# A change to a kernel

A Trainium2 kernel in raw Bass. Each change is traced through the code before it is run; then its result is given, and at the end why.

## The inputs

From the reference program:

~~~python
D_MODEL = 2048
BATCH = 1
SEQ = 256
DEPTH = 2
HEAD_DIM = 128
N_HEADS_A = D_MODEL // HEAD_DIM
N_KV_A = 4
ROT_DIM = HEAD_DIM // 4
IDX_HEADS = 16
IDX_DIM = 64
IDX_ROT = IDX_DIM // 4
TOPK_MAX = 256
N_HEADS_B = D_MODEL // HEAD_DIM
N_KV_B = 4
BLOCK_Q = 128
PLE_DIM = 256
ROPE_THETA = 500000.0
LN_EPS = 1e-5
N_A_LAYERS = DEPTH // 2
N_B_LAYERS = DEPTH - N_A_LAYERS
ALPHA = (2.0 * DEPTH) ** 0.25
BETA = (8.0 * DEPTH) ** -0.25
WIDTH_A = N_HEADS_A * HEAD_DIM
KVW_A = N_KV_A * HEAD_DIM
SPLITS_A = tuple(int(c) for c in np.cumsum([WIDTH_A, KVW_A, KVW_A, WIDTH_A, IDX_HEADS * IDX_DIM, IDX_DIM]))
COLS_A = WIDTH_A + 2 * KVW_A + WIDTH_A + IDX_HEADS * IDX_DIM + IDX_DIM + IDX_HEADS
WIDTH_B = N_HEADS_B * HEAD_DIM
KVW_B = N_KV_B * HEAD_DIM
DEPTH_2 = 1
MIX_WIDTH = D_MODEL
MLA_WIDTH = D_MODEL // 2
HGRN_WIDTH = MIX_WIDTH - MLA_WIDTH
MLA_HEADS = 8
MLA_V_DIM = MLA_WIDTH // MLA_HEADS
MLA_NOPE_DIM = 128
MLA_ROPE_DIM = 64
MLA_Q_RANK = D_MODEL // 4
N_MOD = 6
def setup_inputs(seed=0):
    out = dict(first_inputs(seed))
    for name, value in second_inputs(seed + 1).items():
        if name != "x":
            out[name + "_2"] = value
    return out
def setup_inputs(seed=0):
    import zlib
    import numpy as np
    out = dict(_drawn_inputs(seed))
    spreads = {}
    factors = {'b_mod_2': 3.718,
     'post_mix_g_2': 4.153,
     'pre_mlp_g_2': 4.052,
     'post_mlp_g_2': 4.531,
     'q_norm_g_2': 8.0,
     'kv_norm_g_2': 8.0,
     'hgrn_norm_g_2': 18.612,
     'hgrn_lb_logits_fwd_2': 4.75,
     'hgrn_lb_logits_bwd_2': 4.359}
    for name, (base, spread) in spreads.items():
        noise = np.random.default_rng([zlib.crc32(name.encode()), seed]).standard_normal(out[name].shape)
        drawn = base * np.exp(spread * noise) if base else spread * noise
        out[name] = __import__('jax').numpy.asarray(drawn.astype(out[name].dtype))
    for name, factor in factors.items():
        out[name] = (out[name] * factor).astype(out[name].dtype)
    return out
~~~

## The kernel

This version passes the check below. Parts that the changes do not touch are left out, as marked.

~~~python
from collections import defaultdict, namedtuple
from contextlib import ExitStack
import concourse.bass as bass
from concourse import mybir
F32 = mybir.dt.float32
F32R = mybir.dt.float32r
I32 = mybir.dt.int32
U8 = mybir.dt.uint8
ACT = mybir.ActivationFunctionType
ALU = mybir.AluOpType
AXX = mybir.AxisListType.X
P = 128
RB = 2
T = RB * P
D = 2048
# ... lines 16 to 19 left out
GROUP = NH // NKV
# ... lines 21 to 25 left out
LN_EPS, RMS_EPS = 1e-5, 1e-6
# ... lines 27 to 66 left out
    for n, (name, units, mods, kq, width) in enumerate(STAGES):
# ... lines 68 to 81 left out
PLAN = plan()
def raw_plan():
    at, slots, counts, before = 0, [], [], []
    last, n = [-1] * 4, [0] * 4
    for st in PLAN.values():
        places = range(3 if st.name in THREE_RAW else 4)
        for _ in range(4 * st.units + sum(st.mods)):
# ... lines 89 to 95 left out
    return slots, counts, before, sorted((last[k], k) for k in range(4))
RAW_SLOT, RAW_COUNT, RAW_BEFORE, RAW_LAST = raw_plan()
def quarter_at(st, u, j):
    return st.q0[u] + j + LEAD[st.mods[u]][j]
def slot(st, u, j):
    return (st.r0[u] + j) % RING
# ... lines 102 to 106 left out
class Lane:
# ... lines 108 to 110 left out
    def at(self, key="step"):
        return self.base.get(key, 0) + self.n[key]
    def did(self, ins):
        ins.then_inc(self.step, 1)
        self.n["step"] += 1
    def sync(self):
        self.eng.wait_ge(self.step, self.at())
    def link(self, ins):
        self.did(ins)
        self.sync()
    def loop(self, count, per, body, first=0):
# ... lines 122 to 152 left out
def crossed(x, half, flip=False):
    (plane, _), d = x.ap[1], 0
# ... lines 155 to 157 left out
def build(nc, d, out):
    ctx = ExitStack()
    with ctx:
# ... lines 161 to 163 left out
        def _(eng):
            sync_program(nc, eng, m, d, out)
        @block.gpsimd
        def _(eng):
            pool_program(nc, eng, m, d)
        @block.scalar
        def _(eng):
            scalar_program(nc, eng, m, d)
        @block.vector
        def _(eng):
            vector_program(nc, eng, m, d)
        @block.tensor
        def _(eng):
            tensor_program(nc, eng, m, d)
def memory(nc, ctx, d, out):
# ... lines 179 to 183 left out
    def sem(name):
        return ctx.enter_context(nc.semaphore(name))
    arena = nc.alloc_sbuf_tensor("arena", [P, WORDS], F32)
    base = nc.lookup_mloc(arena).addr
    def at(name, word, shape, dt=F32):
# ... lines 189 to 203 left out
    m.hi, m.lo = sb("w_high", [P, RING, 2048], F32R), sb("w_low", [P, RING, 2048], F32R)
    m.xh, m.xl = sb("x_high", [P, KT, T], F32R), sb("x_low", [P, KT, T], F32R)
    m.const = sb("const", [P, NCONST])
    m.ident, m.ones = m.const[:, C_IDENT:C_IDENT + P], m.const[:, C_ONES:C_ONES + P]
# ... lines 208 to 214 left out
    m.st = sb("stats", [P, RB, 4, 6])
    m.mv = sb("mean_var", [P, 2 * RB, 2])
    m.rstd = sb("rstd", [P, 2 * RB])
    m.msq = sb("mean_square", [P, 2 * RB])
    m.x_sq = sb("x_square_sums", [P, RB, 4])
    m.dummy = sb("credit_word", [P, 1])
    m.res = at("residual", 0, [P, RB, D])
# ... lines 222 to 299 left out
    m.mix = at("mix", 4096, [P, RB, D])
    m.x_ga = at("x_row_gate", 8192, [P, D])
    m.x_pg = at("x_row_post", 10240, [P, D])
    m.x_g1 = at("x_row_gain", 12288, [P, D])
    m.x_sc = at("x_row_scale", 14336, [P, D])
    m.x_sh = at("x_row_shift", 16384, [P, D])
# ... lines 306 to 318 left out
    m.s_raw_used = sem("raw_used")
    m.s_w_high = sem("w_high")
    m.s_w_used = sem("w_used")
    m.s_x_high_ready = sem("x_high_ready")
    m.s_x_low_ready = sem("x_low_ready")
    m.s_y_ready = sem("y_ready")
# ... lines 325 to 341 left out
    m.s_mod_stored = sem("mod_stored")
    m.s_pool_step = sem("pool_step")
    m.s_act_step = sem("act_step")
    m.s_dve_step = sem("dve_step")
# ... lines 346 to 351 stand in the diff
    m.s_ple_free = sem("ple_free")
    m.s_x4_ready = sem("x4_ready")
    m.s_mlp_done = sem("mlp_done")
    m.s_res2_landed = sem("res2_landed")
# ... lines 356 to 436 left out
    m.s_x_sq = sem("x_squares")
    m.s_x_added = sem("x_added")
# ... lines 439 to 448 left out
    m.s_h_oc = sem("h_oc")
    m.s_h_ms1 = sem("h_ms1")
    m.s_h_std = sem("h_std")
    m.s_g_free = [sem(f"product_free_{b}") for b in range(2)]
# ... lines 453 to 458 stand in the diff
        turn(i)
    tail(n - 1)
def rows(ap, n):
# ... lines 462 to 468 left out
def sync_program(nc, sp, m, d, out):
    lane = Lane(sp, m.s_pe_step)
    def load_quarter(st, u, j, src):
        at = quarter_at(st, u, j)
        if RAW_BEFORE[at] >= 0:
            sp.wait_ge(m.s_raw_used, RAW_BEFORE[at] + 5)
        k = RAW_SLOT[at]
        sp.dma_start(m.raw[:, k, 0:st.kq * st.width], src).then_inc(m.s_landed[k], 16)
    def load_tile(at, src):
        sp.wait_ge(m.s_raw_used, RAW_BEFORE[at] + 5)
        k = RAW_SLOT[at]
        sp.dma_start(m.raw[:, k, :], src).then_inc(m.s_landed[k], 16)
    def load_unit(name, u, after=()):
        st = PLAN[name]
# ... lines 483 to 489 left out
    def gemm(name, before_tail=None, next_too=True, after=()):
        st = PLAN[name]
        def turn(i):
            load_unit(name, 2 * i + 1, after)
            load_unit(name, 2 * i + 2, after)
# ... lines 495 to 577 left out
    mlp = PLAN["mlp"]
# ... lines 579 to 590 left out
    lane = Lane(pool, m.s_pool_step)
# ... lines 592 to 612 left out
    for rb in range(RB):
# ... lines 614 to 622 left out
def scalar_program(nc, act, m, d):
    lane = Lane(act, m.s_act_step)
    def high(st, u, js=range(4), aside=None):
# ... lines 626 to 633 left out
    def high_unit(name, u, js=range(4), aside=None):
        high(PLAN[name], u, js, aside)
# ... lines 636 to 643 left out
    def gemm(name, take, next_too=True, late=0, aside=None):
        st = PLAN[name]
        def by(u):
            return aside and (lambda j: aside(4 * u + j + 4 - RING))
        def turn(i):
            high_unit(name, 2 * i + 1, aside=by(2 * i))
            take(st, i, 0)
            high_unit(name, 2 * i + 2, aside=by(2 * i + 1))
            take(st, i, 1)
# ... lines 653 to 664 left out
    def keep(tile, col, func=ACT.Copy):
        def take(st, i, k):
            src = product(st, i, k)
            act.activation(tile[:, :, bass.ds(col + st.width * (2 * i + k), st.width)], src, func).then_inc(m.s_g_free[k], 1)
# ... lines 669 to 671 left out
    def high_columns(k0, uses):
        for q in range(uses):
            n = lane.n["T"]
            act.wait_ge(m.s_t_full[n % 2], n // 2 + 1)
# ... lines 676 to 684 stand in the diff
        high_unit("a_idx", 0, [c])
    mod_bias(0, MODS_FIRST)
    act.wait_ge(m.s_cond_landed, 16)
    act.activation(m.cond[:], m.cond[:], ACT.Silu).then_inc(m.s_cond_ready, 1)
# ... lines 689 to 693 left out
    def index_aside(b):
        if b == KEYS_AT:
            act.wait_ge(m.s_a_ktp, 1)
            act.activation(m.a_ikt[:], m.u[:, 1, 0:T], ACT.Copy).then_inc(m.s_a_k_copied, 1)
# ... lines 698 to 703 left out
        if 0 <= t < IDX_PAIRS:
            act.wait_ge(m.s_a_iqt, t + 1)
            act.activation(m.a_iqt[:, t % 2], m.t[:, 0, 0:T], ACT.Copy).then_inc(m.s_a_iqc, 1)
# ... lines 707 to 713 left out
    def a_scores_aside(b):
# ... lines 715 to 725 left out
        if 0 <= t < PAIRS:
            act.wait_ge(m.s_a_qtp, t + 1)
            act.activation(m.a_qt[:, t % 2], m.t[:, 0, :], ACT.Copy).then_inc(m.s_a_qtc, 1)
# ... lines 729 to 734 left out
    def group_high(c, transposed, done):
        act.wait_ge(transposed, c + 1)
        act.activation(m.xh[:, GROUP * c:GROUP * c + GROUP, :].rearrange("p (a k) t -> p a (k t)", a=2), m.pairs[c % 2][:], ACT.Copy).then_inc(done, 1)
    def probs_copied(c):
        for n in range(3):
# ... lines 740 to 743 left out
            act.activation(m.a_pt[c % 2][:, n], m.g[:, i % 4, :], ACT.Copy).then_inc(m.s_a_ptc, 1)
# ... lines 745 to 748 left out
    probs_copied(3)
    group_high(1, m.s_a_ogt, m.s_a_xh)
    group_high(2, m.s_a_ogt, m.s_a_xh)
    group_high(3, m.s_a_ogt, m.s_a_xh)
# ... lines 753 to 759 stand in the diff
            act.activation(m.ple_s[:, k], src, ACT.Sigmoid).then_inc(m.s_g_free[k], 1)
        gemm(name_ple, gate, late=2)
    def arriving(name):
        high_columns(0, 4)
        high_unit(name, 0, [3])
        high_columns(8, 4)
# ... lines 766 to 774 left out
    def scores_aside(b):
        if b == B_KEYS_AT:
            act.wait_ge(m.s_b_k_t, 1)
            act.activation(m.b_kt[:].rearrange("p (a k) t -> p a (k t)", a=2), m.t[:], ACT.Copy).then_inc(m.s_b_k_copied, 1)
        t = b - B_DOTS_AT
        if 0 <= t < PAIRS:
            act.wait_ge(m.s_b_z, t + 1)
            for hh, bank in enumerate((m.t[:, 1], m.u[:, 1])):
# ... lines 783 to 785 left out
                act.activation(m.b_z11[:, h:h + HD], bank[:, T:384], ACT.Copy, scale=HD ** -0.5).then_inc(m.s_b_zc, 1)
# ... lines 787 to 817 left out
    group_high(1, m.s_b_ogt, m.s_b_xh)
    weights(3)
    group_high(2, m.s_b_ogt, m.s_b_xh)
    group_high(3, m.s_b_ogt, m.s_b_xh)
# ... lines 822 to 828 stand in the diff
        keep(m.pf, 0, ACT.Sigmoid)(st, i, k)
        if (i, k) == (1, 0):
            act.wait_ge(m.s_h_lb, 2)
            act.activation(m.h_l0[:, :, 0], m.h_l0[:, :, 0], ACT.Sigmoid).then_inc(m.s_h_lbs, 1)
    gemm("c_f", forget, late=1)
    high_unit("c_hq", 0, [3])
# ... lines 835 to 847 left out
    def log_f_high(h):
# ... lines 849 to 853 left out
        act.activation(m.h_lfh[:], lf, ACT.Copy).then_inc(m.s_h_lfh, 1)
# ... lines 855 to 861 left out
    def heads_slot(n):
# ... lines 863 to 882 left out
        if p >= 0 and s == 5:
# ... lines 884 to 886 left out
            for rb in range(RB):
                squares = m.h_kt[:, 1, P * rb:P * rb + P] if p == HH - 1 else m.pf[:, rb, HD * p:HD * p + HD]
                act.activation(squares, bank[:, P * rb:P * rb + P], ACT.Square, accum_out=m.h_ms[:, rb, p:p + 1]).then_inc(m.s_h_sq, 1)
    def by_rows(name, first, tile, func, col, slots, ahead):
        st, done = PLAN[name], first
        for u in range(st.units):
            for j in range(4):
                for rb in range(RB):
                    if j == 3:
                        if rb == 0:
                            act.wait_ge(m.s_r_done, done + u + 1)
                        else:
                            act.wait_ge(m.s_w_used, 4 * (st.g0 + u) + 8)
                        act.activation(tile[:, rb, col + st.width * u:col + st.width * (u + 1)], m.g[:, rb, 0:st.width], func).then_inc(m.s_r_free[rb], 1)
                    slots(8 * (done + u) + 2 * j + rb)
                ahead(u, j)
    def ahead_of(name):
        st = PLAN[name]
        def ahead(u, j):
            if j == 0:
                high_unit(name, u, [3])
            elif u + 1 < st.units:
                high_unit(name, u + 1, [j - 1])
            else:
                high_unit(st.next, 0, [j - 1])
        return ahead
    log_f_high(0)
    by_rows("c_hi", 0, m.pv, ACT.Copy, 0, heads_slot, ahead_of("c_hi"))
# ... lines 915 to 921 stand in the diff
        act.wait_ge(m.s_m_pmt, q + 1)
        act.activation(m.xh[:, 2 * q:2 * q + 2, :], bank.rearrange("p (k t) -> p k t", k=2), ACT.Copy).then_inc(m.s_m_pmh, 1)
    uq, ukv = PLAN["uq"], PLAN["ukv"]
    def h_std(heads, n):
        act.wait_ge(m.s_h_ms1, n)
        act.activation(m.h_r[:, :, heads], m.h_ms[:, :, heads], ACT.Sqrt).then_inc(m.s_h_std, 1)
# ... lines 928 to 930 left out
    for j in range(4):
        act.wait_ge(m.s_w_used, 4 * uq.g0 + 4 + j + 1)
        act.activation(m.mq[:, :, 2 * j:2 * j + 2, 0:NOPE + ROPE],
                       m.g[:, 2 * (j % 2):2 * (j % 2) + 2, 0:384].rearrange("p r (h e) -> p r h e", h=2), ACT.Copy).then_inc(m.s_g_free[j % 2], 1)
# ... lines 935 to 942 left out
    for j in range(4):
        act.wait_ge(m.s_w_used, 4 * ukv.g0 + 4 + j + 1)
        act.activation(m.mkv[:, :, 512 * j:512 * j + 512], m.g[:, 2 * (j % 2):2 * (j % 2) + 2, :], ACT.Copy).then_inc(m.s_g_free[j % 2], 1)
# ... lines 946 to 950 left out
    def mla_slot(n):
# ... lines 952 to 967 left out
        if 0 <= h < MH and odd:
# ... lines 969 to 971 left out
            for rb in range(RB):
                act.activation(m.m_lg[:, rb], m.t[:, 1, T * rb:T * rb + T], ACT.Exp, scale=mscale, bias=m.m_nm[:, h % 2, rb:rb + 1],
                               accum_out=m.m_sum[:, h % 2, rb:rb + 1]).then_inc(m.s_m_p, 1)
    oh, om = PLAN["c_oh"], PLAN["c_om"]
    for b in range(8):
        u, j = divmod(b, 4)
        for rb in range(RB):
            mla_slot(2 * b + rb)
        if b % 2:
            k = (b // 2) % 2
            act.wait_ge(m.s_w_used, 4 * (oh.g0 + u) + 4 + j + 1)
            act.activation(m.mix[:, :, 512 * (b // 2):512 * (b // 2) + 512], m.g[:, 2 * k:2 * k + 2, :], ACT.Copy).then_inc(m.s_g_free[k], 1)
        st, v = (oh, b + 3) if b + 3 < 8 else (om, b - 5)
# ... lines 985 to 990 left out
    high(om, 1, [0])
    mla_slot(20)
    high(om, 1, [1, 2, 3])
    act.wait_ge(m.s_cond_landed, 32)
# ... lines 995 to 1009 stand in the diff
    def squares(q, k):
        act.wait_ge(m.s_w_used, 4 * (mlp.g0 + 8 * q + k) + 8)
        lane.did(act.activation(m.ur[:, k % 2], m.g[:, 2 * (k % 2):2 * (k % 2) + 2, :], ACT.Relu))
        act.wait_ge(m.s_act_step, lane.at())
        act.activation(m.ur[:, k % 2], m.ur[:, k % 2], ACT.Square).then_inc(m.s_g_free[k % 2], 1)
    def u_high(q, k):
        for half in range(2):
            b = (mlp_t0 + half) % 2
            act.wait_ge(m.s_t_full[b], (mlp_t0 + half) // 2 + 4 * q + k + 1)
            act.activation(m.uh[:, 4 * k + 2 * half:4 * k + 2 * half + 2, :], m.t[:, b, :].rearrange("p (k t) -> p k t", k=2), ACT.Copy)\
               .then_inc(m.s_x_high_ready, 1)
    mlp_t0 = lane.n["T"]
    def quarter(q, last):
        for k in range(8):
# ... lines 1024 to 1031 left out
            if last and k == 4:
                mod_store(3, MODS_MIXER, MODS_LAST)
            if 1 <= k <= 3:
                u_high(q, k - 1)
            if k < 7 or not last:
# ... lines 1037 to 1043 stand in the diff
    def low(st, u, js=range(4), aside=None):
        n = st.kq * st.width
        for j in js:
            at = quarter_at(st, u, j)
            dve.wait_ge(m.s_w_high, 4 * (st.g0 + u) + j + 1)
            r = slot(st, u, j)
            dve.tensor_tensor(m.lo[:, r, 0:n], m.raw[:, RAW_SLOT[at], 0:n], m.hi[:, r, 0:n].bitcast(F32), ALU.subtract).then_inc(m.s_raw_used, 1)
# ... lines 1051 to 1055 left out
    def low_unit(name, u, js=range(4), aside=None):
        low(PLAN[name], u, js, aside)
    def mod_tile(tile, at):
        dve.wait_ge(m.s_landed[RAW_SLOT[at]], 16 * RAW_COUNT[at])
        w = m.raw[:, RAW_SLOT[at], :]
        stt(w, w, 1.0, m.cond[:], ALU.mult, ALU.mult, accum_out=m.modc[:, tile:tile + 1]).then_inc(m.s_raw_used, 1)
    def mod_rows(part, first, last):
# ... lines 1063 to 1066 left out
        dve.tensor_tensor(m.modr[0:n, :], m.u[0:n, 0, 0:P], m.brow[0:n, :], ALU.add).then_inc(m.s_mod_row, 1)
    def product_done(st, i, k):
        dve.wait_ge(m.s_w_used, 4 * (st.g0 + 2 * i + k) + 8)
    def gemm(name, take=None, next_too=True, late=0, aside=None):
        st = PLAN[name]
# ... lines 1072 to 1076 left out
        def turn(i):
            low_unit(name, 2 * i + 1, aside=by(2 * i))
            after(i, 0)
            low_unit(name, 2 * i + 2, aside=by(2 * i + 1))
            after(i, 1)
# ... lines 1082 to 1090 left out
    def low_columns(k0, uses):
        for q in range(uses):
            n = lane.n["T"]
            dve.wait_ge(m.s_x_high_ready, lane.n["xh"] + 1)
            k = slice(k0 + 2 * q, k0 + 2 * q + 2)
            dve.tensor_tensor(m.xl[:, k, :], m.t[:, n % 2, :].rearrange("p (k t) -> p k t", k=2), m.xh[:, k, :].bitcast(F32), ALU.subtract)\
               .then_inc(m.s_t_free[n % 2], 1)
            lane.n["T"] += 1
            lane.n["xh"] += 1
    def products_kept(name):
        st = PLAN[name]
        used = st.s0 + PRODUCTS.get(name, st.units)
        for b in range(2):
            dve.wait_ge(m.s_g_free[b], used // 2 + 1)
    def rope(x, heads, half, rates, rb, tmp, out=None):
        out = x if out is None else out
        view = [m.cs[:, c, rb, rates:rates + half].unsqueeze(1).unsqueeze(1).broadcast_to((P, heads, 2, half)) for c in range(2)]
        halves = x.rearrange("p h (a e) -> p h a e", a=2)
        by = [tmp[:, c, 0:heads * 2 * half].rearrange("p (h a e) -> p h a e", h=heads, a=2) for c in range(2)]
        for c in range(2):
            lane.did(dve.tensor_tensor(by[c], halves, view[c], ALU.mult))
# ... lines 1112 to 1120 stand in the diff
        lane.sync()
    def mean_square():
# ... lines 1123 to 1128 stand in the diff
        for c in range(4):
            normalise(c)
            if c in (0, 3):
                low_unit(following, 0, [3 if c else 2])
            low_columns(4 * c, 2)
    for c in range(4):
        k = slice(4 * c, 4 * c + 4)
        dve.wait_ge(m.s_x_high_ready, c + 1)
        dve.tensor_tensor(m.xl[:, k, :], m.x0t[:, k, :], m.xh[:, k, :].bitcast(F32), ALU.subtract).then_inc(m.s_x_low_ready, 1)
# ... lines 1138 to 1142 left out
    for rb in range(RB):
# ... lines 1144 to 1152 left out
    dve.tensor_scalar(m.turns[:], m.turns[:], -1.0, 1.5707963267948966, ALU.mult, ALU.add).then_inc(m.s_angles_ready, 1)
# ... lines 1154 to 1157 left out
    for rb in range(RB):
# ... lines 1159 to 1192 left out
    for rb in range(RB):
# ... lines 1194 to 1199 left out
        for lg, first, last in ((lg0, 0, P), (lg1, P, 384)):
# ... lines 1201 to 1209 left out
    def head_low(bank, h):
        xl, xh = (x[:, bass.ds(h, 1), :].rearrange("p k t -> p (k t)") for x in (m.xl, m.xh))
        return dve.tensor_tensor(xl, m.t[:, bank, T:2 * T], xh.bitcast(F32), ALU.subtract)
    def group_low(c, high_ready, done):
        dve.wait_ge(high_ready, c + 1)
        xl, xh = (x[:, GROUP * c:GROUP * c + GROUP, :].rearrange("p (a k) t -> p a (k t)", a=2) for x in (m.xl, m.xh))
# ... lines 1216 to 1237 left out
    def norm_and_embed(name_out, name_ple, layer):
        def add(st, i, k):
# ... lines 1240 to 1243 left out
            stt(m.res[:, :, chunk(u)], m.res[:, :, chunk(u)], ALPHA, m.g[:, 2 * k:2 * k + 2, :], ALU.mult, ALU.add).then_inc(m.s_g_free[k], 1)
            dve.wait_ge(m.s_g_free[k], s + 2)
            for rb in range(RB):
                lane.did(dve.bn_stats(m.st[:, rb, u, :], m.res[:, rb, chunk(u)]))
        gemm(name_out, add, late=2)
        lane.sync()
# ... lines 1250 to 1256 stand in the diff
                lane.did(stt(x[rb], x[rb], m.mv[:, rb, 0:1], m.row_g[:, chunk(c)], ALU.subtract, ALU.mult))
            lane.sync()
            for rb in range(RB):
                stt(x[rb], x[rb], m.rstd[:, rb:rb + 1], m.row_b[:, chunk(c)], ALU.mult, ALU.add).then_inc(m.s_y_ready, 1)
                lane.n["y"] += 1
        arriving(layer_normed, name_ple)
        dve.wait_ge(m.s_y_ready, lane.n["y"])
        def embed(st, i, k):
# ... lines 1265 to 1272 left out
            dve.wait_ge(m.s_g_free[k], s + 2)
            dve.wait_ge(m.s_ple_full, 4 * layer + u + 1)
            dve.tensor_tensor(m.ple_s[:, k], m.ple_s[:, k], m.u[:], ALU.mult).then_inc(m.s_ple_free, 1)
            dve.wait_ge(m.s_ple_free, 4 * layer + u + 2)
            ins = dve.tensor_tensor(x, x, m.ple_s[:, k], ALU.add)
            if layer == 0:
                ins.then_inc(m.s_y_ready, 1)
# ... lines 1280 to 1349 left out
    def normed(x, gain, shift, out, following):
        def scaled(c):
            for rb in range(RB):
                lane.did(stt(out[:, rb, chunk(c)], x[:, rb, chunk(c)], m.rstd[:, rb:rb + 1], gain[:, chunk(c)], ALU.mult, ALU.mult))
            lane.sync()
            o = out[:, :, chunk(c)]
            dve.tensor_tensor(o, o, shift[:, chunk(c)].unsqueeze(1).broadcast_to((P, RB, 512)), ALU.add).then_inc(m.s_y_ready, 1)
            lane.n["y"] += 1
        arriving(scaled, following)
# ... lines 1359 to 1365 stand in the diff
        dve.wait_ge(m.s_h_lbs, 1)
        f = m.pf[:, :, 512 * u:512 * u + 512]
        bound = m.h_l0[:, u // 2, 0, 512 * (u % 2):512 * (u % 2) + 512].unsqueeze(1).broadcast_to((P, RB, 512))
        lane.link(dve.tensor_scalar(m.h_t[:], f, -1.0, 1.0, ALU.mult, ALU.add))
        lane.link(dve.tensor_tensor(m.h_t[:], m.h_t[:], bound, ALU.mult))
        dve.tensor_tensor(f, f, m.h_t[:], ALU.add).then_inc(m.s_h_fr, 1)
    def forget(st, i, k):
        if (i, k) == (0, 1):
            dve.wait_ge(m.s_h_rows, 64)
            for dr in range(2):
                bound = m.h_l0[:, dr, 0]
                dve.tensor_tensor(bound, bound, m.h_l0[:, dr, 1], ALU.subtract).then_inc(m.s_h_lb, 1)
# ... lines 1378 to 1400 left out
    def decayed(h, group):
        dve.wait_ge(m.s_h_ex, 4 * h + 2 * group + 2)
        for l in range(4):
            half = P >> (4 * group + l)
# ... lines 1405 to 1444 left out
    def mla_norm(n):
        if n == MLA_STD_SLOT - 1:
# ... lines 1447 to 1452 left out
            for s, n0 in parts:
                for rb in range(RB):
                    lane.did(dve.bn_aggr(m.mv[:, n0 + rb, :], m.st[:, rb, n0 // RB:n0 // RB + 1, :]))
            lane.sync()
# ... lines 1457 to 1463 stand in the diff
                    if n0 + rb < 2 * RB - 1:
                        lane.did(ins)
            ins.then_inc(m.s_m_norm, 1)
        if n == MLA_STD_SLOT + 4:
            lane.link(dve.memset(m.m_krd[:], 0.0))
# ... lines 1469 to 1484 left out
    for q, bank in enumerate((m.u[:, 0], m.u[:, 1], m.g[:, 3])):
        dve.wait_ge(m.s_m_pmh, q + 1)
        k = slice(2 * q, 2 * q + 2)
        dve.tensor_tensor(m.xl[:, k, :], bank.rearrange("p (k t) -> p k t", k=2), m.xh[:, k, :].bitcast(F32), ALU.subtract).then_inc(m.s_m_pml, 1)
# ... lines 1489 to 1525 left out
    for rb in range(RB):
# ... lines 1527 to 1533 left out
    def mla_slot(n):
# ... lines 1535 to 1549 left out
        if 0 <= h - 2 < MH and not odd:
            c = h - 2
            dve.wait_ge(m.s_m_xh, c + 1)
            dve.tensor_tensor(m.xl[:, c, :], m.u[:, 1, T:2 * T], m.xh[:, c, :].bitcast(F32), ALU.subtract).then_inc(m.s_m_done, 1)
    oh, om = PLAN["c_oh"], PLAN["c_om"]
# ... lines 1555 to 1561 left out
    def add_mix(b):
        k = b % 2
        dve.wait_ge(m.s_w_used, 4 * om.g0 + 4 + b + 1)
        x = m.mix[:, :, chunk(b % 4)]
        dve.tensor_tensor(x, x, m.g[:, 2 * k:2 * k + 2, :], ALU.add).then_inc(m.s_g_free[k], 1)
        dve.wait_ge(m.s_g_free[k], (om.s0 + b) // 2 + 2)
# ... lines 1568 to 1573 stand in the diff
    for k in range(2):
        dve.wait_ge(m.s_g_free[k], om.s0 // 2 + 1)
    add_mix(0)
    low(om, 0, [3])
# ... lines 1578 to 1584 left out
    add_mix(3)
    low(om, 1, [2])
    add_mix(4)
    low(om, 1, [3])
    add_mix(5)
# ... lines 1590 to 1623 stand in the diff
    def hidden_low(q, k):
        for half in range(2):
            b = (t0 + half) % 2
            dve.wait_ge(m.s_x_high_ready, x0 + 8 * q + 2 * k + half + 1)
            s = slice(4 * k + 2 * half, 4 * k + 2 * half + 2)
            dve.tensor_tensor(m.ul[:, s, :], m.t[:, b, :].rearrange("p (k t) -> p k t", k=2), m.uh[:, s, :].bitcast(F32), ALU.subtract)\
               .then_inc(m.s_t_free[b], 1)
    def hidden_quarter(q, last):
        for k in range(8):
# ... lines 1633 to 1644 left out
            if k >= 4:
# ... lines 1646 to 1650 left out
                dve.wait_ge(m.s_w_used, 4 * (mlp.g0 + 8 * q + k) + 8)
# ... lines 1652 to 1654 left out
                ins.then_inc(m.s_g_free[k % 2], 1)
                if last:
                    dve.wait_ge(m.s_g_free[k % 2], mlp.s0 // 2 + 4 * q + k // 2 + 2)
                    for rb in range(RB):
                        lane.did(dve.bn_stats(m.st[:, rb, k - 4, :], m.y[:, rb, chunk(k - 4)]))
    def gain_chunk(c):
        y = m.y[:, :, chunk(c)]
        lane.did(dve.tensor_tensor(y, y, m.z_pg[:, chunk(c)].unsqueeze(1).broadcast_to((P, RB, 512)), ALU.mult))
    for q in range(4):
        hidden_quarter(q, q == 3)
    lane.sync()
# ... lines 1666 to 1672 stand in the diff
            stt(x, m.y[:, rb, chunk(c)], m.rstd[:, rb:rb + 1], x, ALU.mult, ALU.add).then_inc(m.s_mlp_done, 1)
def tensor_program(nc, pe, m, d):
    lane = Lane(pe, m.s_pe_step)
    def quarter(st, u, j, pair, x0, first, last, xh=m.xh, xl=m.xl, middle=None):
        pe.wait_ge(m.s_raw_used, quarter_at(st, u, j) + 5)
        for kk in range(st.kq):
            if middle and kk == st.kq // 2:
                middle()
            for rb in range(RB):
                a, w = slice(P * rb, P * rb + P), (slot(st, u, j), slice(st.width * kk, st.width * kk + st.width))
                bank = m.g[:, 2 * pair + rb, 0:st.width]
                parts = ((xh, m.hi), (xh, m.lo), (xl, m.hi))
                for n, (x, wt) in enumerate(parts):
# ... lines 1686 to 1691 stand in the diff
            quarter(st, u, j, pair, 4 * j, j == 0, j == 3, xh, xl)
            if aside:
                aside(j)
    def gemm(name, after=None, first=None, aside=None):
        st = PLAN[name]
        def pair(i, first=None):
# ... lines 1698 to 1706 left out
    def mod_turn(first, last):
        n = last - first
        pe.transpose(m.u[0:n, 0, 0:P], m.modc[:, first:last], m.ident).then_inc(m.s_mod_turned, 1)
    def bank_for_columns():
        n = lane.n["T"]
        pe.wait_ge(m.s_t_free[n % 2], n // 2 + 1)
        lane.n["T"] += 1
        return n % 2
    def blocks(b, src):
        for kt in range(2):
            for rb in range(RB):
                ins = pe.transpose(m.t[:, b, T * kt + P * rb:T * kt + P * rb + P], src(kt, rb), m.ident)
        ins.then_inc(m.s_t_full[b], 1)
    def columns(x, uses, y_total=0, per_chunk=0):
        base = lane.n["y"]
        for q in range(uses):
            if per_chunk:
                pe.wait_ge(m.s_y_ready, base + per_chunk * (q // 2 + 1))
# ... lines 1725 to 1727 left out
    def arriving(x, y_total, per_chunk):
        def go(st):
            n, y = lane.n["T"], lane.n["y"]
            pe.wait_ge(m.s_g_free[0], st.s0 // 2 + 1)
            def arrive(c):
                if per_chunk:
                    pe.wait_ge(m.s_y_ready, y + per_chunk * (c + 1))
                for q in (2 * c, 2 * c + 1):
                    blocks(bank_for_columns(), lambda kt, rb: x[:, rb, T * q + P * kt:T * q + P * kt + P])
            arrive(0)
            for c in range(4):
                for b in range(2):
                    pe.wait_ge(m.s_t_free[b], (n + 2 * c + 2 + 1 - b) // 2 + 1)
# ... lines 1741 to 1746 stand in the diff
            pe.wait_ge(m.s_t_free[b], (n + 1 - b) // 2 + 1)
    def pieces(dst, src, n, sem):
        for a in range(n):
            ins = pe.transpose(dst(a), src(a), m.ident)
        ins.then_inc(sem, 1)
    def first_columns(st):
        pe.wait_ge(m.s_g_free[0], st.s0 // 2 + 1)
# ... lines 1754 to 1816 left out
        for n, (lg, first) in enumerate(((lg0, 0), (lg1, 0), (lg1, P))):
# ... lines 1818 to 1854 left out
    def groups_arriving(done, last_columns):
        def go(st):
            for j in range(4):
                pe.wait_ge(done, j + 1)
                quarter(st, 0, j, 0, 4 * j, j == 0, j == 3)
                if j == 0:
                    last_columns()
# ... lines 1862 to 1908 left out
    def later_sums(c):
        pe.wait_ge(m.s_b_spr, 2 * c + 2)
        first, second = m.b_sp[c], m.b_sp2[c]
# ... lines 1912 to 1971 left out
    def heads_slot(n):
# ... lines 1973 to 2019 left out
        if p >= 0 and s == 5:
# ... lines 2021 to 2024 left out
            pe.wait_ge(m.s_r_free[RB - 1], 1 + p // 4)
            for blk in range(RB):
                for k in range(RB):
# ... lines 2028 to 2040 stand in the diff
            for j in range(4):
                pe.wait_ge(m.s_raw_used, quarter_at(st, u, j) + 5)
                for rb in range(RB):
                    if j == 0 and first + u:
                        pe.wait_ge(m.s_r_free[rb], first + u)
                    ins = half(st, u, j, m.g[:, rb], rb, 4 * j, j == 0, j == 3)
                    if rb:
                        ins.then_inc(m.s_w_used, 1)
# ... lines 2049 to 2056 left out
    for q, bank in enumerate((m.u[:, 0], m.u[:, 1], m.g[:, 3])):
        for kt in range(2):
# ... lines 2059 to 2062 left out
    for rb in range(RB):
# ... lines 2064 to 2072 left out
    for st, x0 in ((uq, 0), (ukv, 4)):
# ... lines 2074 to 2132 left out
    oh, om = PLAN["c_oh"], PLAN["c_om"]
    for b in range(8):
        u, j = divmod(b, 4)
        k = (b // 2) % 2
        if b % 2 == 0:
            pe.wait_ge(m.s_g_free[k], (oh.s0 + b // 2) // 2 + 1)
        pe.wait_ge(m.s_raw_used, quarter_at(oh, u, j) + 5)
        for rb in range(RB):
            ins = half(oh, u, j, m.g[:, 2 * k + rb], rb, 8 + 4 * (b % 2), b % 2 == 0, b % 2 == 1)
            if rb:
# ... lines 2143 to 2149 stand in the diff
        if j == 0:
            pe.wait_ge(m.s_m_done, 4 + 4 * u + 2)
        pe.wait_ge(m.s_raw_used, quarter_at(om, u, j) + 5)
        for rb in range(RB):
            ins = half(om, u, j, m.g[:, 2 * k + rb], rb, 4 * u, True, True)
            if rb:
# ... lines 2156 to 2163 stand in the diff
        for half in range(2):
            b = (t0 + half) % 2
            pe.wait_ge(m.s_t_free[b], (t0 + half) // 2 + 4 * q + k + 1)
            blocks(b, lambda kt, rb: m.ur[:, k % 2, rb, T * half + P * kt:T * half + P * kt + P])
    def hidden_quarter(q, first=None, last=False):
        for k in range(8):
# ... lines 2170 to 2172 left out
            elif k == 4:
                pe.wait_ge(m.s_g_free[0], mlp.s0 // 2 + 4 * q + 3)
                for j in range(4):
                    if j == 2:
                        hidden_columns(q, 3)
                    for half in range(2):
                        pe.wait_ge(m.s_t_free[(t0 + half) % 2], (t0 + half) // 2 + 4 * q + j + 2)
# ... lines 2180 to 2188 left out
def shape_constants():
# ... lines 2190 to 2201 left out
    def level(l):
        half = P >> l
# ... lines 2204 to 2290 left out
~~~

## The check

Each version is built for the chip and then run in the instruction-level simulator with its race detector on. The run must end, and the outputs must be finite and agree with the reference within bounds. A version can fail by a data race, a semaphore race, a deadlock, NaN or inf, wrong values, a read of memory that it has not written, or a refusal by the build. The simulator fills memory that was never written with NaN and refuses most reads of bytes that still belong to an earlier tile.

## Change 1, to the kernel above

~~~diff
--- before.py
+++ after.py
@@ -346,6 +346,9 @@
     m.s_pe_step = sem("pe_step")
     m.s_angles_ready = sem("angles_ready")
     m.s_sin_ready = sem("sin_ready")
+    m.s_first_rows = sem("first_rows_whole")
+    m.s_first_gate = sem("first_rows_gate")
+    m.s_om_rows = sem("mix_rows_whole")
     m.s_var_ready = sem("var_ready")
     m.s_std_ready = sem("std_ready")
     m.s_ple_full = sem("ple_full")
@@ -453,6 +456,8 @@
     m.s_t_full = [sem(f"transposed_full_{b}") for b in range(2)]
     m.s_t_free = [sem(f"transposed_free_{b}") for b in range(2)]
     return m
+ROWS_TWO = ((0, 0), (0, 1), (1, 0), (1, 1), (0, 2), (1, 2), (0, 3), (1, 3))
+ROWS_THREE = ((0, 0), (0, 1), (0, 2), (1, 0), (1, 1), (1, 2), (0, 3), (1, 3))
 def gemm_turns(st, turn, tail):
     n = st.units // 2
     for i in range(n - 1):
@@ -676,9 +681,18 @@
             act.activation(m.xh[:, k0 + 2 * q:k0 + 2 * q + 2, :], m.t[:, n % 2, :].rearrange("p (k t) -> p k t", k=2), ACT.Copy)\
                .then_inc(m.s_x_high_ready, 1)
             lane.n["T"] += 1
-    def std(n, columns=RB):
-        act.wait_ge(m.s_var_ready, n)
-        act.activation(m.rstd[:, 0:columns], m.msq[:, 0:columns], ACT.Sqrt).then_inc(m.s_std_ready, 1)
+    def std(first=0, last=RB):
+        lane.n["var"] += 1
+        act.wait_ge(m.s_var_ready, lane.n["var"])
+        act.activation(m.rstd[:, first:last], m.msq[:, first:last], ACT.Sqrt).then_inc(m.s_std_ready, 1)
+    def row_high(items, some):
+        for i in some:
+            rb, c = items[i]
+            n = lane.n["T"]
+            act.wait_ge(m.s_t_full[n % 2], n // 2 + 1)
+            act.activation(m.xh[:, 4 * c:4 * c + 4, P * rb:P * rb + P], m.t[:, n % 2, :].rearrange("p (k t) -> p k t", k=4), ACT.Copy)\
+               .then_inc(m.s_x_high_ready, 1)
+            lane.n["T"] += 1
     for c in range(4):
         act.wait_ge(m.s_xt_landed[c], 16)
         act.activation(m.xh[:, 4 * c:4 * c + 4, :], m.x0t[:, 4 * c:4 * c + 4, :], ACT.Copy).then_inc(m.s_x_high_ready, 1)
@@ -753,7 +767,7 @@
     high_unit("a_out", 0, [3])
     def norm_and_embed(name_out, name_ple, layer):
         gemm(name_out, nothing, late=1)
-        std(layer + 1)
+        std()
         arriving(name_ple)
         def gate(st, i, k):
             src = product(st, i, k)
@@ -822,7 +836,7 @@
     high_unit("b_out", 0, [3])
     norm_and_embed("b_out", "ple1", 1)
     high_unit("c_f", 0, [2])
-    std(3)
+    std()
     arriving("c_f")
     act.wait_ge(m.s_res_stored, 16)
     def forget(st, i, k):
@@ -915,7 +929,7 @@
     def with_norm(n):
         heads_slot(n)
         if n == MLA_STD_SLOT:
-            std(4, 2 * RB)
+            std(0, 2 * RB)
     by_rows("c_mla", 2, m.pm, ACT.Copy, 0, heads_slot, ahead_of("c_mla"))
     by_rows("c_hg", 4, m.pg, ACT.Silu, 0, with_norm, ahead_of("c_hg"))
     for q, bank in enumerate((m.u[:, 0], m.u[:, 1], m.g[:, 3])):
@@ -995,15 +1009,21 @@
     act.activation(m.cond[:], m.cond[:], ACT.Silu).then_inc(m.s_cond_ready, 1)
     act.wait_ge(m.s_gain_rows_landed, 64)
     act.activation(m.x_sc[:], m.x_sc[:], ACT.Identity, bias=1.0).then_inc(m.s_x_scale, 1)
-    high_unit("mlp", 0, [0, 1])
-    std(5)
+    high_unit("mlp", 0, [0])
+    def whole(rb):
+        std(rb, rb + 1)
+        for c in range(4):
+            act.wait_ge(m.s_x_added, 4 * rb + c + 1)
+            act.activation(m.mix[:, rb, 512 * c:512 * c + 512], m.res[:, rb, 512 * c:512 * c + 512], ACT.Square, accum_out=m.x_sq[:, rb, c:c + 1]).then_inc(m.s_x_sq, 1)
+        std(rb, rb + 1)
+    whole(0)
+    high_unit("mlp", 0, [1])
+    row_high(ROWS_THREE, [0, 1])
     high_unit("mlp", 0, [2])
-    for c in range(4):
-        for rb in range(RB):
-            act.wait_ge(m.s_x_added, 2 * c + rb + 1)
-            act.activation(m.mix[:, rb, 512 * c:512 * c + 512], m.res[:, rb, 512 * c:512 * c + 512], ACT.Square, accum_out=m.x_sq[:, rb, c:c + 1]).then_inc(m.s_x_sq, 1)
-    std(6)
-    arriving("mlp")
+    whole(1)
+    row_high(ROWS_THREE, [2, 3, 4])
+    high_unit("mlp", 0, [3])
+    row_high(ROWS_THREE, [5, 6, 7])
     mlp = PLAN["mlp"]
     def mlp_high(q, k, js=range(4)):
         high(mlp, 8 * q + k, js)
@@ -1037,7 +1057,7 @@
                 mlp_high(q, k + 1, [3])
     for q in range(4):
         quarter(q, q == 3)
-    std(7)
+    std()
 def vector_program(nc, dve, m, d):
     lane = Lane(dve, m.s_dve_step)
     stt = dve.scalar_tensor_tensor
@@ -1112,9 +1132,19 @@
         lane.sync()
         lane.did(dve.tensor_tensor(out[:, :, 0:half], by[0][:, :, 0, :], by[1][:, :, 1, :], ALU.subtract))
         lane.link(dve.tensor_tensor(out[:, :, half:2 * half], by[1][:, :, 0, :], by[0][:, :, 1, :], ALU.add))
-    def inverse_std(n, columns=RB):
-        dve.wait_ge(m.s_std_ready, n)
-        lane.link(dve.reciprocal(m.rstd[:, 0:columns], m.rstd[:, 0:columns]))
+    def inverse_std(first=0, last=RB):
+        lane.n["std"] += 1
+        dve.wait_ge(m.s_std_ready, lane.n["std"])
+        lane.link(dve.reciprocal(m.rstd[:, first:last], m.rstd[:, first:last]))
+    def row_low(items, i):
+        rb, c = items[i]
+        n = lane.n["T"]
+        dve.wait_ge(m.s_x_high_ready, lane.n["xh"] + 1)
+        k, t = slice(4 * c, 4 * c + 4), slice(P * rb, P * rb + P)
+        dve.tensor_tensor(m.xl[:, k, t], m.t[:, n % 2, :].rearrange("p (k t) -> p k t", k=4), m.xh[:, k, t].bitcast(F32), ALU.subtract)\
+           .then_inc(m.s_t_free[n % 2], 1)
+        lane.n["T"] += 1
+        lane.n["xh"] += 1
     def spread(n_chunks):
         for rb in range(RB):
             lane.did(dve.bn_aggr(m.mv[:, rb, :], m.st[:, rb, 0:n_chunks, :]))
@@ -1123,6 +1153,10 @@
         mean, var = m.mv[:, 0:RB, 0], m.mv[:, 0:RB, 1]
         lane.link(dve.tensor_tensor(m.msq[:, 0:RB], mean, mean, ALU.mult))
         stt(m.msq[:, 0:RB], m.msq[:, 0:RB], RMS_EPS, var, ALU.add, ALU.add).then_inc(m.s_var_ready, 1)
+    def row_mean_square(rb):
+        mean, var = m.mv[:, rb, 0:1], m.mv[:, rb, 1:2]
+        lane.link(dve.tensor_tensor(m.msq[:, rb:rb + 1], mean, mean, ALU.mult))
+        stt(m.msq[:, rb:rb + 1], m.msq[:, rb:rb + 1], RMS_EPS, var, ALU.add, ALU.add).then_inc(m.s_var_ready, 1)
     def chunk(c):
         return slice(512 * c, 512 * c + 512)
     def arriving(normalise, following):
@@ -1250,7 +1284,7 @@
         spread(4)
         dve.tensor_scalar(m.msq[:, 0:RB], m.mv[:, 0:RB, 1], LN_EPS, None, ALU.add).then_inc(m.s_var_ready, 1)
         dve.wait_ge(m.s_rows_landed, 32 * (layer + 1))
-        inverse_std(layer + 1)
+        inverse_std()
         def layer_normed(c):
             x = [m.res[:, rb, chunk(c)] for rb in range(RB)]
             for rb in range(RB):
@@ -1359,7 +1393,7 @@
     lane.sync()
     spread(4)
     mean_square()
-    inverse_std(3)
+    inverse_std()
     normed(m.res, m.c_g1, m.c_sh, m.c_h, "c_f")
     def forget_gates(u):
         dve.wait_ge(m.s_g_free[u % 2], PLAN["c_f"].s0 // 2 + u // 2 + 2)
@@ -1457,7 +1491,7 @@
             lane.link(dve.tensor_tensor(m.msq[:], m.mv[:, :, 0], m.mv[:, :, 0], ALU.mult))
             stt(m.msq[:], m.msq[:], RMS_EPS, m.mv[:, :, 1], ALU.add, ALU.add).then_inc(m.s_var_ready, 1)
         if n == MLA_STD_SLOT + 1:
-            inverse_std(4, 2 * RB)
+            inverse_std(0, 2 * RB)
             for s, n0 in parts:
                 for rb in range(RB):
                     ins = stt(m.pm[:, rb, s], m.pm[:, rb, s], m.rstd[:, n0 + rb:n0 + rb + 1], m.m_rg[:, s], ALU.mult, ALU.mult)
@@ -1568,6 +1602,17 @@
         if b >= 4:
             for rb in range(RB):
                 lane.did(dve.bn_stats(m.st[:, rb, b % 4, :], m.mix[:, rb, chunk(b % 4)]))
+    def add_row(b, rb):
+        k, c = b % 2, b % 4
+        x = m.mix[:, rb, chunk(c)]
+        if rb == 0:
+            dve.wait_ge(m.s_om_rows, b - 5)
+            lane.link(dve.tensor_tensor(x, x, m.g[:, 2 * k, :], ALU.add))
+        else:
+            dve.wait_ge(m.s_w_used, 4 * om.g0 + 4 + b + 1)
+            dve.tensor_tensor(x, x, m.g[:, 2 * k + 1, :], ALU.add).then_inc(m.s_g_free[k], 1)
+            dve.wait_ge(m.s_g_free[k], (om.s0 + b) // 2 + 2)
+        lane.did(dve.bn_stats(m.st[:, rb, c, :], x))
     mla_slot(16)
     low(om, 0, [2])
     mla_slot(17)
@@ -1590,34 +1635,64 @@
     def mix_gain(c):
         x = m.mix[:, :, chunk(c)]
         lane.did(dve.tensor_tensor(x, x, m.x_pg[:, chunk(c)].unsqueeze(1).broadcast_to((P, RB, 512)), ALU.mult))
+    def mix_gain_row(rb, c):
+        x = m.mix[:, rb, chunk(c)]
+        lane.did(dve.tensor_tensor(x, x, m.x_pg[:, chunk(c)], ALU.mult))
+    def whole(rb):
+        lane.sync()
+        lane.link(dve.bn_aggr(m.mv[:, rb, :], m.st[:, rb, 0:4, :]))
+        row_mean_square(rb)
+        for c in (2, 3):
+            mix_gain_row(rb, c)
+        inverse_std(rb, rb + 1)
+        for c in range(4):
+            x = m.res[:, rb, chunk(c)]
+            stt(x, m.mix[:, rb, chunk(c)], m.rstd[:, rb:rb + 1], x, ALU.mult, ALU.add).then_inc(m.s_x_added, 1)
+    def second(rb):
+        dve.wait_ge(m.s_x_sq, 4 * rb + 4)
+        lane.link(dve.tensor_reduce(m.msq[:, rb:rb + 1], m.x_sq[:, rb, :], AXX, ALU.add))
+        dve.tensor_scalar(m.msq[:, rb:rb + 1], m.msq[:, rb:rb + 1], 1.0 / D, RMS_EPS, ALU.mult, ALU.add).then_inc(m.s_var_ready, 1)
+        inverse_std(rb, rb + 1)
+    def mlp_normed(rb, c):
+        o = m.mix[:, rb, chunk(c)]
+        lane.link(stt(o, m.res[:, rb, chunk(c)], m.rstd[:, rb:rb + 1], m.x_g1[:, chunk(c)], ALU.mult, ALU.mult))
+        dve.tensor_tensor(o, o, m.x_sh[:, chunk(c)], ALU.add).then_inc(m.s_y_ready, 1)
+        lane.n["y"] += 1
     dve.wait_ge(m.s_x_gains, 1)
     lane.sync()
     mix_gain(0)
+    add_row(6, 0)
     mix_gain(1)
-    add_mix(6)
-    lane.sync()
-    mix_gain(2)
+    add_row(7, 0)
+    dve.wait_ge(m.s_res2_landed, 16)
+    whole(0)
     low_unit("mlp", 0, [0])
-    add_mix(7)
-    lane.sync()
-    spread(4)
-    mean_square()
-    mix_gain(3)
-    dve.wait_ge(m.s_res2_landed, 16)
-    inverse_std(5)
-    lane.sync()
-    for c in range(4):
-        for rb in range(RB):
-            x = m.res[:, rb, chunk(c)]
-            stt(x, m.mix[:, rb, chunk(c)], m.rstd[:, rb:rb + 1], x, ALU.mult, ALU.add).then_inc(m.s_x_added, 1)
-    low_unit("mlp", 0, [1])
-    dve.wait_ge(m.s_x_sq, 2 * 4)
-    lane.link(dve.tensor_reduce(m.msq[:, 0:RB], m.x_sq[:], AXX, ALU.add))
-    dve.tensor_scalar(m.msq[:, 0:RB], m.msq[:, 0:RB], 1.0 / D, RMS_EPS, ALU.mult, ALU.add).then_inc(m.s_var_ready, 1)
-    inverse_std(6)
+    add_row(6, 1)
+    second(0)
     dve.wait_ge(m.s_x_gains, 2)
     dve.wait_ge(m.s_rows2_landed, 64)
-    normed(m.res, m.x_g1, m.x_sh, m.mix, "mlp")
+    mlp_normed(0, 0)
+    mlp_normed(0, 1)
+    row_low(ROWS_THREE, 0)
+    low_unit("mlp", 0, [1])
+    row_low(ROWS_THREE, 1)
+    mlp_normed(0, 2)
+    add_row(7, 1)
+    row_low(ROWS_THREE, 2)
+    whole(1)
+    low_unit("mlp", 0, [2])
+    second(1)
+    mlp_normed(1, 0)
+    mlp_normed(1, 1)
+    row_low(ROWS_THREE, 3)
+    mlp_normed(1, 2)
+    row_low(ROWS_THREE, 4)
+    mlp_normed(0, 3)
+    row_low(ROWS_THREE, 5)
+    low_unit("mlp", 0, [3])
+    row_low(ROWS_THREE, 6)
+    mlp_normed(1, 3)
+    row_low(ROWS_THREE, 7)
     mlp = PLAN["mlp"]
     dve.wait_ge(m.s_cond_ready, 2)
     t0, x0 = lane.n["T"], lane.n["xh"]
@@ -1666,7 +1741,7 @@
     spread(4)
     mean_square()
     gain_chunk(3)
-    inverse_std(7)
+    inverse_std()
     for c in range(4):
         for rb in range(RB):
             x = m.res[:, rb, chunk(c)]
@@ -1686,6 +1761,15 @@
                     ins = pe.matmul(bank, x[:, x0 + kk, a], wt[(slice(None),) + w],
                                     start=first and kk == 0 and n == 0, stop=last and kk == st.kq - 1 and n == 2)
         ins.then_inc(m.s_w_used, 1)
+    def half(st, u, j, bank, rb, x0, first, last, middle=None, at=1):
+        for kk in range(st.kq):
+            if middle and kk == at:
+                middle()
+            w = (slot(st, u, j), slice(st.width * kk, st.width * kk + st.width))
+            for n, (x, wt) in enumerate(((m.xh, m.hi), (m.xh, m.lo), (m.xl, m.hi))):
+                ins = pe.matmul(bank[:, 0:st.width], x[:, x0 + kk, P * rb:P * rb + P], wt[(slice(None),) + w],
+                                start=first and kk == 0 and n == 0, stop=last and kk == st.kq - 1 and n == 2)
+        return ins
     def unit(st, u, half_s, pair, xh=m.xh, xl=m.xl, aside=None):
         pe.wait_ge(m.s_g_free[pair], half_s + 1)
         for j in range(4):
@@ -1741,6 +1825,31 @@
                 quarter(st, 0, c, 0, 4 * c, c == 0, c == 3, middle=(lambda: arrive(c + 1)) if c < 3 else None)
             lane.n["y"] += y_total
         return go
+    def rows_arriving(x, items):
+        n, y = None, None
+        def turn(i):
+            rb, c = items[i]
+            pe.wait_ge(m.s_y_ready, y + i + 1)
+            b = bank_for_columns()
+            for kt in range(4):
+                ins = pe.transpose(m.t[:, b, P * kt:P * kt + P], x[:, rb, 512 * c + P * kt:512 * c + P * kt + P], m.ident)
+            ins.then_inc(m.s_t_full[b], 1)
+        def begin():
+            nonlocal n, y
+            n, y = lane.n["T"], lane.n["y"]
+            turn(0)
+        def go(st):
+            if n is None:
+                begin()
+            pe.wait_ge(m.s_g_free[0], st.s0 // 2 + 1)
+            for i, (rb, c) in enumerate(items):
+                pe.wait_ge(m.s_t_free[(n + i) % 2], (n + i) // 2 + 2)
+                pe.wait_ge(m.s_raw_used, quarter_at(st, 0, c) + 5)
+                ins = half(st, 0, c, m.g[:, rb], rb, 4 * c, c == 0, c == 3, (lambda: turn(i + 1)) if i + 1 < len(items) else None, 1 if i < 2 else 2)
+                if (1 - rb, c) in items[:i]:
+                    ins.then_inc(m.s_w_used, 1)
+            lane.n["y"] += len(items)
+        return begin, go
     def columns_split():
         n = lane.n["T"]
         for b in range(2):
@@ -2028,13 +2137,6 @@
                     ins = pe.matmul(bank[:, P * blk:P * blk + P], m.h_at[:, p % 2, 2 * k + blk, :], m.pv[:, k, HD * p:HD * p + HD],
                                     start=k == 0, stop=k == 1)
             ins.then_inc(m.s_h_o, 1)
-    def half(st, u, j, bank, rb, x0, first, last):
-        for kk in range(st.kq):
-            w = (slot(st, u, j), slice(st.width * kk, st.width * kk + st.width))
-            for n, (x, wt) in enumerate(((m.xh, m.hi), (m.xh, m.lo), (m.xl, m.hi))):
-                ins = pe.matmul(bank[:, 0:st.width], x[:, x0 + kk, P * rb:P * rb + P], wt[(slice(None),) + w],
-                                start=first and kk == 0 and n == 0, stop=last and kk == st.kq - 1 and n == 2)
-        return ins
     def by_rows(name, first, slots):
         st = PLAN[name]
         for u in range(st.units):
@@ -2143,7 +2245,7 @@
                 ins.then_inc(m.s_w_used, 1)
             mla_slot(2 * b + rb)
     rest = list(range(16, MLA_FIRST_SLOT + 2 * MH + 4))
-    for b in range(8):
+    for b in range(6):
         u, j = divmod(b, 4)
         k = j % 2
         pe.wait_ge(m.s_g_free[k], (om.s0 + b) // 2 + 1)
@@ -2156,8 +2258,13 @@
                 ins.then_inc(m.s_w_used, 1)
             if rest:
                 mla_slot(rest.pop(0))
+    for rb in range(RB):
+        for j in range(2, 4):
+            pe.wait_ge(m.s_g_free[j % 2], (om.s0 + 4 + j) // 2 + 1)
+            pe.wait_ge(m.s_raw_used, quarter_at(om, 1, j) + 5)
+            half(om, 1, j, m.g[:, 2 * (j % 2) + rb], rb, 4, True, True).then_inc(m.s_w_used if rb else m.s_om_rows, 1)
     mlp = PLAN["mlp"]
-    first = arriving(m.mix, 4, 1)
+    _, first = rows_arriving(m.mix, ROWS_THREE)
     t0 = lane.n["T"] + 8
     def hidden_columns(q, k):
         pe.wait_ge(m.s_g_free[k % 2], mlp.s0 // 2 + 4 * q + k // 2 + 2)
~~~

### Trace

1. Hunks in order.
   - Memory: three semaphores, `s_first_rows`, `s_first_gate`, `s_om_rows`.
   - Module: `ROWS_TWO` and `ROWS_THREE`, lists of (rb, c).
   - Scalar: `std(first, last)` with counter `lane.n["var"]`; new `row_high` reads `m.t`, writes `m.xh`, increments `s_x_high_ready`; callers of `std` renumbered; before the MLP, `whole(0)`, `whole(1)` and `row_high` replace the two-row squares and `arriving("mlp")`.
   - Vector: `inverse_std` with counter `lane.n["std"]`; `row_low`, `row_mean_square`, `add_row`, `mix_gain_row`, `whole`, `second`, `mlp_normed`; a new order of calls before `mlp`.
   - Tensor: `half` moved up with `middle` and `at`; `rows_arriving`; the last two `om` quarters run row by row over the banks of `m.g`.

2. Tensor tail of `om`. Trips b = 0..5 are as before. Then rb=0: j=2 writes `m.g[:, 0]`, j=3 writes `m.g[:, 2]`, each adding 1 to `s_om_rows`. rb=1 writes `m.g[:, 1]` and `m.g[:, 3]`, adding 1 to `s_w_used`. Does rb=1 wait on a release that comes late? Its wait, `(om.s0 + 4 + j) // 2 + 1`, is the value rb=0 already passed, from `add_mix(4)` and `add_mix(5)`, so PE gets through all four without `add_row`. `add_row(6, 0)` waits for `b - 5` = 1, `add_row(7, 0)` for 2. `add_row(6, 1)` waits for `4 * om.g0 + 4 + 7`, the seventh quarter. PE writes bank 1 or 3 while Vector reads 0 or 2, so there is no bank conflict. These counts agree.

3. Are MLA slots lost with six trips instead of eight? `rest` starts at 16. The `om` quarter b=4 waits `s_m_done` at 10, and at most eight pops precede that wait, so the PE work behind the last head must already be popped by then. At most twelve pops are therefore enough for the work that can be seen.

4. Counts of std. Scalar values are 1, 2, 3, 4 for the earlier calls, 5 and 6 in `whole(0)`, 7 and 8 in `whole(1)`, 9 at the end. Vector: 1 to 4, `whole(0)` 5, `second(0)` 6, `whole(1)` 7, `second(1)` 8, last 9. One `s_var_ready` increment precedes each. The numbering matches.

5. Data in row 0. Vector `whole(0)` syncs, aggregates, increments var to 5, then its `stt` calls read `m.mix[:, 0, c]` and add to `s_x_added`. Scalar waits c+1 before it writes the square into the same chunk. `second(0)` waits `s_x_sq` at 4 before `mlp_normed(0, c)` overwrites it. `rstd[:, 0:1]` is rewritten by Scalar only after var 6, which follows all four `s_x_added`. Every overlap here is ordered by a semaphore.

6. `rows_arriving`. Items: 0 (0,0), 1 (0,1), 2 (0,2), 3 (1,0), 4 (1,1), 5 (1,2), 6 (0,3), 7 (1,3). `s_w_used` is added at 3, 4, 5 and 7, that is for quarters 0, 1, 2, 3 in order. Item 6 adds nothing, since (1,3) is not earlier. Start flags fall on c=0 and stop on c=3 for each of the banks `m.g[:, 0]` and `m.g[:, 1]`; the Trainium skill's PSUM page says a first matmul clears bits only in its own bank, so the two open groups are independent.

7. Hand run of the three queues from the MLP start.
   - Scalar: high [0]; `whole(0)`; high [1]; row_high items 0, 1; high [2]; `whole(1)`; row_high items 2, 3, 4; high [3]; items 5, 6, 7.
   - Vector: `whole(0)`; low [0]; `add_row(6, 1)`; `second(0)`; normed (0,0), (0,1); `row_low` 0; low [1]; `row_low` 1; normed (0,2); `add_row(7, 1)`; `row_low` 2; `whole(1)`; low [2]; `second(1)`; and so on.
   - PE: turn 0; half 0 with turn 1 inside; half 1 with turn 2 inside; half 2 with turn 3 inside.

8. First trips. `whole(0)` on both engines meets: var 5, std 5, x_added 1..4, x_sq 4, var 6, std 6. Vector then writes y for items 0 and 1. PE turn 0 fills a bank, Scalar item 0 follows high [1], Vector `row_low` 0 frees it. PE half 0 starts: t_free is met and low [0] is done; at kk=1, turn 1 has its y. Scalar item 1 follows. Vector low [1] has its high [1], then `row_low` 1. PE half 1 runs, and turn 2 has y from normed (0,2), so `s_t_full` rises for item 2.

9. Middle trip. Who copies item 2? After items 0 and 1, Scalar runs high [2] and then `whole(1)`, whose first act is `std(1, 2)`: `act.wait_ge(m.s_var_ready, lane.n["var"])` with 7. Vector has given 6. The seventh comes from `row_mean_square(1)` in Vector's `whole(1)`.

10. Vector stands before that, in `row_low(ROWS_THREE, 2)`: `dve.wait_ge(m.s_x_high_ready, lane.n["xh"] + 1)`. With X for the count before the MLP, items 0 and 1 brought it to X+2, and this needs X+3. The third increment is Scalar's `row_high(ROWS_THREE, [2, 3, 4])`, printed after `whole(1)`.

11. Could another increment meet X+3? The printed writers of `s_x_high_ready` are the initial four, `high_columns`, `row_high` and `u_high`; `u_high` belongs to the MLP loop, later on the same Scalar queue. The pairing is one count per Vector use, and `hidden_low` relies on it through `x0`. Could another increment give var 7? All its writers are on Vector, behind the blocked wait. Neither side has another source.

12. Does engine queueing help? The skill's PSUM page calls the ScalarE and VectorE queues strict FIFO, so `row_high` item 2 cannot pass the waiting Sqrt, nor `whole(1)` the waiting subtraction. PE then halts in half 2 on `s_t_free`, which `row_low` 2 would raise.

13. Weighing: the counters, banks and row-wise data order hold up to this point. Scalar waits for var 7 from Vector's `whole(1)`, and Vector waits for item 2's high part from Scalar's code after its own `whole(1)`. The cycle depends on no timing and is met before any output is stored. The forecast is a hang.

Verdict before the run: it deadlocks (chance of passing: 2 in 100).

### Result

The version deadlocked.

~~~text
DeadlockException: Deadlock detected!
simulate(): machine quiescent with 29 timeline(s) still parked — deadlock:
  core 0 I-13086: parked on SemWait { wait: SyncWait { sync_type: semaphore, id: 248, ant_name: Some("transposed_free_0"), wait_mode: sem_ge_imm, wait_value: Some(21), wait_reg: None }, receive_overhead_ns: 12 }
  core 0 I-16553: parked on SemWait { wait: SyncWait { sync_type: semaphore, id: 96, ant_name: Some("barrier_Pool_Activation_PE_DVE_SP_gather"), wait_mode: sem_ge_imm, wait_value: Some(4), wait_reg: None }, receive_overhead_ns: 8 }
  core 0 I-2745: parked on SemWait { wait: SyncWait { sync_type: semaphore, id: 140, ant_name: Some("var_ready"), wait_mode: sem_ge_imm, wait_value: Some(7), wait_reg: None }, receive_overhead_ns: 8 }
  core 0 I-5148: parked on SemWait { wait: SyncWait { sync_type: semaphore, id: 107, ant_name: Some("x_high_ready"), wait_mode: sem_ge_imm, wait_value: Some(43), wait_reg: None }, receive_overhead_ns: 7 }
[cut]
~~~

## Trying a fix

Steps 9 to 12 found it: `var_ready` 7 is Scalar's wait in `whole(1)`, `x_high_ready` 43 is Vector's in `row_low` 2, `transposed_free_0` 21 is PE's in half 2. A repair must copy item 2 before Scalar's `whole(1)`; this keeps Vector's order. The message is cut.

~~~diff
--- before.py
+++ after.py
@@ -1021,6 +1021,7 @@
     row_high(ROWS_THREE, [0, 1])
     high_unit("mlp", 0, [2])
+    row_high(ROWS_THREE, [2])
     whole(1)
-    row_high(ROWS_THREE, [2, 3, 4])
+    row_high(ROWS_THREE, [3, 4])
     high_unit("mlp", 0, [3])
     row_high(ROWS_THREE, [5, 6, 7])
~~~

Item 2 needs only `mlp_normed(0, 2)` and the bank freed by `row_low` 0, both ahead of Vector's wait, so its copy lets Vector reach `whole(1)` and give var 7. Items 3 to 7 then follow in one order on all three engines, with counts unchanged. The remaining risk lies in left-out lines: slot waits inside `high`, or another reader of `s_y_ready`, which now rises by eight instead of four. Chance of passing: 85 in 100.

The patched version passed the check.

The pass confirms the cycle and the repair in the simulator; the patched version was not run on a chip. The patch cures the fault: Vector's `whole(1)` already stood behind item 2's copy, and Scalar's now does too.

"Must copy item 2 before Scalar's `whole(1)`" is too strict: by the printed order, moving `row_low(ROWS_THREE, 2)` after Vector's `second(1)` breaks the cycle too (not run). "Needs only" is wrong: turn 2 also stands behind `half` 1's waits on `row_low` 1 and low [1].

## Why change 1 failed

Two in-order queues must not reach a pair of waits in which each wait's increment stands only behind the other wait. The rule comes from the code's waits and from the PSUM page, which calls the ScalarE and VectorE queues strict FIFO. Before the change, both rows' statistics ended on both engines before `arriving` began its column copies. The failing version would hang a chip too (not run), since no timing enters the cycle.

The trace in hindsight. Steps 9 and 10 decided it, and they hold. Step 12's stop of the tensor queue on `s_t_free` matches the message as well. Step 3 rested on left-out lines: the length of `rest` depends on `MLA_FIRST_SLOT`, which is not printed. The pass of the patched version, which keeps the six trips, supports it in the simulator. Step 11 counted only the printed writers of `s_x_high_ready` and `s_var_ready`, and the parked waits agree with it. Its "behind the blocked wait" is true only of the `s_var_ready` increments still to come; the first six stood ahead of that wait, as step 9 counts them.

To carry over. When a change reorders work on two in-order engines that wait on each other, write both call orders side by side and check that each item's producer stands before any wait whose increment lies behind that item's consumer.
